# A change to a kernel

A Trainium2 kernel in raw Bass. Each change is traced through the code before it is run; then its result is given, and at the end why.

## The inputs

From the reference program:

~~~python
D_MODEL = 1024
BATCH = 1
SEQ = 256
DEPTH = 1
MLA_HEADS = 8
MLA_NOPE = 64
MLA_ROPE = 32
MLA_QK = MLA_NOPE + MLA_ROPE
MLA_V = 64
MLA_W = MLA_HEADS * MLA_V
MLA_Q_RANK = 256
MLA_KV_RANK = 128
ROPE_THETA = 10000.0
Q_BLOCK = 128
RWKV_HEADS = 8
RWKV_N = 64
RWKV_W = RWKV_HEADS * RWKV_N
DECAY_LORA = 64
AAA_LORA = 64
GATE_LORA = 128
MIX_W = MLA_W + RWKV_W
MLA_IN = MLA_Q_RANK + MLA_KV_RANK + MLA_ROPE
RWKV_IN = 3 * RWKV_W + DECAY_LORA + AAA_LORA + GATE_LORA
IN_W = MLA_IN + RWKV_IN
N_GROUPS = 4
EXPERTS_PER_GROUP = 8
N_EXPERTS = N_GROUPS * EXPERTS_PER_GROUP
TOP_K = 2
D_EXPERT = 256
NORM_EPS = 1e-6
LNX_EPS = 64e-5
DEPTH_2 = 2
A_HEADS = 8
A_NOPE = 64
A_ROPE = 32
A_KV_RANK = 128
A_V_DIM = 64
A_SCALE = (A_NOPE + A_ROPE) ** -0.5
IDX_HEADS = 8
IDX_DIM = 64
TOPK_MAX = 256
B_HEADS = 4
B_QK_DIM = 64
B_V_DIM = 2 * B_QK_DIM
C_HEADS = 16
C_GROUPS = 4
C_HPG = C_HEADS // C_GROUPS
C_DIM = 64
CMP_LEN = 32
CMP_STRIDE = 16
CMP_HIDDEN = 128
SEL_BLOCK = 64
SEL_TOPN = 16
def setup_inputs(seed=0):
    out = dict(first_inputs(seed))
    for name, value in second_inputs(seed + 1).items():
        if name != "x":
            out[name + "_2"] = value
    return out
def setup_inputs(seed=0):
    import zlib
    import numpy as np
    out = dict(_drawn_inputs(seed))
    spreads = {}
    factors = {'g_cq': 3.49,
     'rw_w2': 3.15,
     'rw_k_k': 4.184,
     'rw_k_a': 4.534,
     'rw_lnx_g': 2.893,
     'rw_lnx_b': 3.533,
     'b_group': 5.366,
     'b_expert': 4.38,
     'norm_mix_2': 5.955,
     'norm_ffn_2': 6.47,
     'norm_final_2': 8.102,
     'ev_kv_gain_2': 8.0,
     'ev_lambda_2': 7.837,
     'ev_subln_2': 8.0,
     'od_cmp_pe_2': 15.657}
    for name, (base, spread) in spreads.items():
        noise = np.random.default_rng([zlib.crc32(name.encode()), seed]).standard_normal(out[name].shape)
        drawn = base * np.exp(spread * noise) if base else spread * noise
        out[name] = __import__('jax').numpy.asarray(drawn.astype(out[name].dtype))
    for name, factor in factors.items():
        out[name] = (out[name] * factor).astype(out[name].dtype)
    return out
~~~

## The kernel

This version passes the check below. Parts that the changes do not touch are left out, as marked.

~~~python
import math
from collections import namedtuple
from contextlib import ExitStack
import numpy as np
import concourse.bass as bass
from concourse import mybir
ALU = mybir.AluOpType
ACT = mybir.ActivationFunctionType
AX_X = mybir.AxisListType.X
F32 = mybir.dt.float32
BF16 = mybir.dt.bfloat16
F16 = mybir.dt.float16
I32 = mybir.dt.int32
P = 128
SEQ = 256
TT = SEQ // P
D = 1024
KC = D // P
EPS = 1e-6
# ... lines 20 to 22 left out
W_SCALE = 64.0
# ... lines 24 to 36 left out
D_EXPERT = 256
CAP = 32
GROUP = P // CAP
# ... lines 40 to 45 left out
HALF = 64
# ... lines 47 to 52 left out
C_H, C_G, C_DIM = 16, 4, 64
CMP_LEN, CMP_STRIDE = 32, 16
N_CMP = SEQ // CMP_STRIDE - 1
CMP_KEYS = N_CMP + 1
# ... lines 57 to 59 left out
def shape_constants():
# ... lines 61 to 76 left out
    before = (i < j).astype(np.float32) - (i < half)
# ... lines 78 to 80 left out
    r, col = i % HALF, np.arange(HALF)[None, :]
# ... lines 82 to 108 left out
class Stage:
    def __init__(self, nc, name, names):
        self.nc, self.name, self.names = nc, name, names
    def __enter__(self):
        self.sems = [self.nc.alloc_semaphore(f"{self.name}_{n}") for n in self.names]
        return self.sems
    def __exit__(self, *exc):
        if exc[0] is None:
            self.nc.clear_and_free_semaphores(self.sems)
            self.nc.all_engine_barrier()
# ... lines 119 to 126 left out
        self.flat, self.at = flat, 0
# ... lines 128 to 130 left out
        own = self.flat[:, self.at:self.at + words]
# ... lines 132 to 137 left out
class Projection:
    NAMES = ["gain_in", "w0_in", "w1_in", "recips", "rstd", "normed", "turned", "high_T", "low_T", "hi_ready", "lo_ready", "product",
             "moved", "norm_link"]
    def __init__(self, nc, name, ctx, con, src, gain, w, tiles, y, first, late=None, rooms=None, ready=None):
        sb = lambda n, s, d=F32: ctx.enter_context(nc.sbuf_tensor(f"{name}_{n}", s, d))
        self.late, self.ready = late, ready
        big_sb = (lambda n, s, d=F32: rooms[n].take(s, d)) if rooms else sb
        self.nc, self.con, self.src, self.gain, self.w, self.tiles, self.y = nc, con, src, gain, w, tiles, y
# ... lines 146 to 221 left out
        link = Link(dve, self.norm_link)
# ... lines 223 to 247 left out
    def multiply(self, pe, k):
# ... lines 249 to 252 left out
        for term, (x, w) in enumerate(((self.sT_hi, self.w_hi), (self.sT_lo, self.w_hi), (self.sT_hi, self.w_lo))):
            if term == 2:
                pe.wait_ge(self.lo_ready, k + 1)
            for t in range(TT):
                for c in range(KC):
                    if k == 0 and t == 0 and term < 2:
                        pe.wait_ge(self.low_T if term else self.high_T, c + 1)
                    ins = self.nc.tensor.matmul(self.pY[:, slot, t, 0:n], x[:, c, t * P:(t + 1) * P], w[:, slot, c, 0:n],
                                                start=(term == 0 and c == 0), stop=(term == 2 and c == KC - 1),
                                                skip_group_check=True)
        ins.then_inc(self.product, 1)
    def move(self, act, k):
        at, n = self.tiles[k]
        act.wait_ge(self.product, k + 1)
        self.nc.scalar.activation(self.y[:, :, at:at + n], self.pY[:, k % 2, :, 0:n], ACT.Copy,
                                  scale=1.0 / W_SCALE).then_inc(self.moved, 1)
# ... lines 269 to 274 left out
def out_swiglu(nc, name, con, oT, w_out, wt, pairs_in, gain, n_blocks, w_gate, w_up, w_down, x, xn, start=(), last=None):
    NJ = D_EXPERT // P
    turns = (n_blocks - 1) // 2
    oT_hi, oT_lo = oT
    with ExitStack() as ctx:
        sb = lambda n, s, d=F32: ctx.enter_context(nc.sbuf_tensor(f"{name}_{n}", s, d))
        w_up32, w_down32 = sb("w_up32", [P, 2, 2, KC, D_EXPERT]), sb("w_down32", [P, 2, 2, D])
        wu_hi, wu_lo = (sb(n, [P, 2, 2, KC, D_EXPERT], F16) for n in ("wu_hi", "wu_lo"))
        wd_hi, wd_lo = (sb(n, [P, 2, NJ, D], F16) for n in ("wd_hi", "wd_lo"))
        wo_hi, wo_lo = (sb(n, [P, KC, D], F16) for n in ("wo_hi", "wo_lo"))
        hT_hi, hT_lo = (sb(n, [P, KC, SEQ], F16) for n in ("hT_hi", "hT_lo"))
        gated, hidden = sb("gated", [P, 2, NJ * SEQ]), sb("hidden", [P, 2, NJ * SEQ])
        h_hi, h_lo = (sb(n, [P, 2, NJ * SEQ], F16) for n in ("h_hi", "h_lo"))
        zeros = sb("zeros", [P, 512], BF16)
        gcol, st, halves = sb("gcol", [P, KC]), sb("st", [P, 3, TT]), sb("halves", [P, 2])
        end_row = sb("end_row", [P, D]) if last else None
        end_halves, end_st = sb("end_halves", [P, TT, 2]), sb("end_st", [P, 3, TT])
        pG = ctx.enter_context(nc.psum_tensor(f"{name}_pG", [P, 2, 512], F32))
        pU = ctx.enter_context(nc.psum_tensor(f"{name}_pU", [P, 2, 512], F32))
        pY = ctx.enter_context(nc.psum_tensor(f"{name}_pY", [P, TT, D], F32))
# ... lines 295 to 301 stand in the diff
                              "silu_done", "hidden_ready", "hidden_hi", "hidden_lo", "down_done", "summed", "vlink", "gate_in", "gate_hi",
                              "row_in", "x_final", "end_squares", "end_recips", "end_roots", "end_rows", "stored"]) as sems:
            (pair2_in, pair3_in, gain_in, wo_high, wo_low, out_done, x_added, x_squares, x_recips, x_roots, normed, xn_turned, hT_high,
             hT_low, up0_in, up1_in, down0_in, down1_in, zeroed, up_hi, up_lo, down_hi, down_lo, up_done, silu_done, hidden_ready, hidden_hi,
             hidden_lo, down_done, summed, vlink, gate_in, gate_hi, row_in, x_final, end_squares, end_recips, end_roots, end_rows,
# ... lines 307 to 318 left out
            with nc.Block(no_gpsimd_drain=True) as block:
                @block.sync
                def _(sp):
                    def load(e, s):
                        sp.wait_ge(up_lo, e + 1)
# ... lines 324 to 327 left out
                    for n, arrived in ((2, pair2_in), (3, pair3_in)):
                        sp.dma_start(wo32[n], wov[:, 2 * n:2 * n + 2, :]).then_inc(arrived, 16)
                    sp.dma_start(gcol[:], cols(gain)).then_inc(gain_in, 16)
                    sp.dma_start(w_up32[:, 0, 0, :, :], w_gate(0)).then_inc(gate_in, 16)
                    sp.sem_inc(up_in[0], 16)
                    sp.dma_start(w_up32[:, 0, 1, :, :], w_up(0)).then_inc(up_in[0], 16)
# ... lines 334 to 340 stand in the diff
                            load(i * 2 + s, s)
                    if n_blocks % 2:
                        load(n_blocks - 1, 0)
# ... lines 344 to 351 left out
                def _(act):
                    copy = lambda o, i, scale=1.0: nc.scalar.activation(o, i, ACT.Copy, scale=scale)
                    def split_up(e, s, turn):
                        act.wait_ge(up_in[s], turn * 32 + 32)
                        act.wait_ge(up_done, e + 1)
# ... lines 357 to 359 left out
                    def rest(e, s, turn):
                        act.wait_ge(up_done, e + 3)
                        act.wait_ge(hidden_ready, e + 1)
                        nc.scalar.activation(gated[:, s, :], pG[:, s, :], ACT.Silu, scale=1.0 / W_SCALE).then_inc(silu_done, 1)
                        act.wait_ge(down_done, e + 1)
                        act.wait_ge(down_in[s], turn * 16 + 16)
                        copy(wd_hi[:, s, :, :], w_down32[:, s, :, :], W_SCALE).then_inc(down_hi, 1)
                        act.wait_ge(hidden_ready, e + 3)
                        copy(h_hi[:, s, :], hidden[:, s, :]).then_inc(hidden_hi, 1)
                    def root(t):
                        act.wait_ge(x_recips, t + 1)
                        nc.scalar.activation(st[:, 2, t:t + 1], st[:, 1, t:t + 1], ACT.Sqrt).then_inc(x_roots, 1)
                        act.wait_ge(x_roots, t + 1)
                    def high_T(t):
                        for c in range(KC):
                            if c % 2 == 0:
                                act.wait_ge(xn_turned, KC // 2 * t + c // 2 + 1)
                            copy(hT_hi[:, c, t * P:(t + 1) * P], turned_of(t, c), gcol[:, c:c + 1]).then_inc(hT_high, 1)
                    act.wait_ge(pairs_in, 2 * 16)
# ... lines 379 to 385 stand in the diff
                    nc.scalar.activation(xn[:, 0, :], x[:, 0, :], ACT.Square, accum_out=st[:, 0, 0:1]).then_inc(x_squares, 1)
                    root(0)
                    copy(xn[:, 0, 0:512], x[:, 0, 0:512], st[:, 2, 0:1]).then_inc(normed, 1)
                    act.wait_ge(up_in[0], 32)
                    copy(wu_hi[:, 0, 1, :, :], w_up32[:, 0, 1, :, :], W_SCALE).then_inc(up_hi, 1)
                    act.wait_ge(gain_in, 16)
                    high_T(0)
                    for n in range(2):
                        own = slice(n * 512, (n + 1) * 512)
                        act.wait_ge(x_added, 3 + n)
                        nc.scalar.activation(xn[:, 1, own], x[:, 1, own], ACT.Square, accum_out=halves[:, n:n + 1]).then_inc(x_squares, 1)
                    root(1)
                    copy(xn[:, 1, 0:512], x[:, 1, 0:512], st[:, 2, 1:2]).then_inc(normed, 1)
                    high_T(1)
                    blocks_with_next(act, split_up, rest)
                    if last:
                        act.wait_ge(hidden_hi, n_blocks)
                        nc.scalar.activation(end_st[:, 2, :], st[:, 2, :], ACT.Sqrt)
                        for t in range(TT):
# ... lines 405 to 410 left out
                            nc.scalar.activation(end_st[:, 2, t:t + 1], end_st[:, 1, t:t + 1], ACT.Sqrt).then_inc(end_roots, 1)
                @block.vector
                def _(dve):
                    link = Link(dve, vlink)
                    def less(out, whole, scale, hi):
                        return nc.vector.scalar_tensor_tensor(out, whole, scale, hi, ALU.mult, ALU.subtract)
# ... lines 417 to 419 left out
                    def split_up(e, s, turn):
# ... lines 421 to 423 left out
                        ins.then_inc(up_lo, 1)
                    def rest(e, s, turn):
# ... lines 426 to 433 left out
                        less(h_lo[:, s, :], into, 1.0, h_hi[:, s, :]).then_inc(hidden_lo, 1)
# ... lines 435 to 439 left out
                    def x_recip(t):
                        link(nc.vector.tensor_scalar(st[:, 0, t:t + 1], st[:, 0, t:t + 1], 1.0 / D, EPS, ALU.mult, ALU.add))
                        nc.vector.reciprocal(st[:, 1, t:t + 1], st[:, 0, t:t + 1]).then_inc(x_recips, 1)
                    def low_T(t):
                        for c in range(KC):
                            dve.wait_ge(hT_high, t * KC + c // 2 * 2 + 2)
                            nc.vector.scalar_tensor_tensor(hT_lo[:, c, t * P:(t + 1) * P], turned_of(t, c), gcol[:, c:c + 1],
                                                           hT_hi[:, c, t * P:(t + 1) * P], ALU.mult, ALU.subtract).then_inc(hT_low, 1)
                    nc.vector.memset(zeros[:], 0.0).then_inc(zeroed, 1)
                    dve.sem_inc(hidden_ready, 2)
# ... lines 450 to 457 stand in the diff
                    split_one(0, 0)
                    dve.wait_ge(x_squares, 1)
                    x_recip(0)
                    dve.wait_ge(x_roots, 1)
                    nc.vector.tensor_scalar(xn[:, 0, 512:D], x[:, 0, 512:D], st[:, 2, 0:1], None, ALU.mult).then_inc(normed, 1)
                    dve.wait_ge(up_hi, 1)
                    split_one(0, 1).then_inc(up_lo, 1)
# ... lines 465 to 472 left out
                    nc.vector.tensor_scalar(xn[:, 1, 512:D], x[:, 1, 512:D], st[:, 2, 1:2], None, ALU.mult).then_inc(normed, 1)
                    low_T(1)
                    blocks_with_next(dve, split_up, rest)
                    def add_final(t):
                        for n in range(2):
                            own = x[:, t, n * 512:(n + 1) * 512]
                            dve.wait_ge(summed, 2 * t + n + 1)
                            nc.vector.scalar_tensor_tensor(own, pY[:, t, n * 512:(n + 1) * 512], 1.0 / W_SCALE, own, ALU.mult,
                                                           ALU.add).then_inc(x_final, 1)
                    def end_recip(t):
# ... lines 483 to 485 left out
                        nc.vector.reciprocal(end_st[:, 1, t:t + 1], end_st[:, 0, t:t + 1]).then_inc(end_recips, 1)
# ... lines 487 to 500 left out
                def _(pe):
# ... lines 502 to 506 left out
                    def turn(t, order):
                        pe.wait_ge(normed, order)
                        if t:
                            pe.wait_ge(hT_low, KC)
                        for c in range(KC):
                            ins = T.transpose(turned_of(t, c), xn[:, t, c::KC], con["identity"])
                            if c % 2:
                                ins.then_inc(xn_turned, 1)
                    def clear(t, n, order):
                        pe.wait_ge(x_added, order)
                        T.matmul(pY[:, t, n * 512:(n + 1) * 512], zeros[:, 0:P], zeros[:], start=True, stop=False, skip_group_check=True)
                    def up(e, s, turn):
                        pe.wait_ge(up_lo, e + 3)
                        for m, p in enumerate((pG, pU)):
                            for j in range(NJ):
                                n = 0
                                for c in range(KC):
                                    for w, h in ((wu_hi, hT_hi), (wu_hi, hT_lo), (wu_lo, hT_hi)):
                                        ins = T.matmul(p[:, s, j * SEQ:(j + 1) * SEQ], w[:, s, m, c, j::NJ], h[:, c, :], start=(n == 0),
# ... lines 526 to 531 stand in the diff
                        return T.matmul(pY[:, t, half * 512:(half + 1) * 512], h[:, s, at:at + P], w[:, s, j, half * 512:(half + 1) * 512],
                                        start=False, stop=stop, skip_group_check=True)
                    def down(e, s, turn):
                        pe.wait_ge(down_lo, e + 3)
                        pe.wait_ge(hidden_lo, e + 1)
                        for t in range(TT):
                            for j in range(NJ):
# ... lines 539 to 542 left out
                    def last_down(e, s):
                        pe.wait_ge(down_lo, e + 3)
                        pe.wait_ge(hidden_lo, e + 1)
                        for t in range(TT):
                            for half in range(2):
                                for j in range(NJ):
                                    for n in range(3):
                                        ins = down_one(s, t, j, half, n, j == NJ - 1 and n == 2)
                                ins.then_inc(summed, 1)
# ... lines 552 to 562 stand in the diff
                    for n in range(2):
                        for c in range(KC):
                            for term in range(3):
                                ins = project(1, c, n, term, c == 0 and term == 0, c == KC - 1 and term == 2)
# ... lines 567 to 578 stand in the diff
                        up(i * 2 + 2, 0, i + 1)
                        down(i * 2 + 1, 1, i)
                    if n_blocks % 2 == 0:
                        up(n_blocks - 1, 1, turns)
# ... lines 583 to 585 left out
MOE_NAMES = ["up0_in", "up1_in", "down0_in", "down1_in", "weight0_in", "weight1_in", "zeroed", "up_hi", "up_lo", "down_hi", "down_lo",
             "up_done", "silu_done", "hidden_ready", "hidden_hi", "hidden_lo", "down_done", "summed", "vlink", "x_turned", "pick_turned",
             "x_hi", "x_lo", "wT_out", "stored", "ring_in"]
X_ORDER = [(t, half) for half in range(2) for t in range(TT)]
def all_experts(nc, con, keep, w_gate, w_up, w_down, scratch, x, ring, slots, pB, sems, x_summed):
    (up0_in, up1_in, down0_in, down1_in, weight0_in, weight1_in, zeroed, up_hi, up_lo, down_hi, down_lo, up_done, silu_done,
     hidden_ready, hidden_hi, hidden_lo, down_done, summed, vlink, x_turned, pick_turned, x_hi, x_lo, wT_out, stored, ring_in) = sems
    up_in, down_in, weight_in = [up0_in, up1_in], [down0_in, down1_in], [weight0_in, weight1_in]
    NJ = D_EXPERT // P
# ... lines 595 to 600 left out
    hT_hi, hT_lo = (room.take([P, KC, SEQ], F16) for _ in range(2))
    wT = room.take([P, SEQ])[0:N_EXPERTS]
    wu_hi, wu_lo = (room.take([P, 2, 2, KC, D_EXPERT], F16) for _ in range(2))
# ... lines 604 to 608 left out
    pG, pU = pB[:, 0:2, :], pB[:, 2:4, :]
# ... lines 610 to 667 left out
    def vector(dve):
# ... lines 669 to 673 left out
        def less(out, whole, scale, hi):
            return nc.vector.scalar_tensor_tensor(out, whole, scale, hi, ALU.mult, ALU.subtract)
# ... lines 676 to 709 left out
    def tensor(pe):
# ... lines 711 to 716 left out
        def up(e, s, turn):
            pe.wait_ge(up_lo, e + 3)
            for m, p in enumerate((pG, pU)):
                for j in range(NJ):
                    n = 0
                    for c in range(KC):
                        for w, h in ((wu_hi, hT_hi), (wu_hi, hT_lo), (wu_lo, hT_hi)):
                            ins = nc.tensor.matmul(p[:, s, j * SEQ:(j + 1) * SEQ], w[:, s, m, c, j::NJ],
                                                   h[:, c, :], start=(n == 0), stop=(n == 3 * KC - 1))
                            n += 1
            ins.then_inc(up_done, 1)
# ... lines 728 to 777 left out
def ring_load(views, slots, sources, n):
    turn, at = divmod(n, 3 * GROUP)
# ... lines 780 to 786 left out
def few_experts(nc, con, keep, views, slots, sources, x, h, y, room, small, pB, sems, x_summed, select):
    (used, gathered, h_ready, pick_split, slots_turned, slots_ready, silu_done, hidden_ready, hidden_turned, hidT_ready, y_left, y_right,
     scattered, summed, vlink, weights_summed, weighted, half_down, last_in, selected) = sems
    NJ = D_EXPERT // P
# ... lines 791 to 798 left out
    pG, pU, pD = pB[:, 0, :], pB[:, 1, :], pB[:, 2:4, :]
# ... lines 800 to 814 left out
        sp.wait_ge(used, max(n for n in range(N_LOADS) if plan[n][0] in WT_SLOTS) // GROUP + 1)
# ... lines 816 to 839 left out
        link = Link(dve, vlink)
# ... lines 841 to 882 left out
    def tensor(pe):
        ident = con["identity"]
# ... lines 885 to 916 left out
        def up(g, kind, into):
            wait_slots(g, kind)
            for c in range(KC):
                if kind == 0 and c % 4 == 0:
                    pe.wait_ge(h_ready, 2 * g + 1 + c // 4)
                for i in range(GROUP):
                    held = views[plan[(g * 3 + kind) * GROUP + i][0]]
                    ins = nc.tensor.matmul(into[i * CAP:(i + 1) * CAP, 0:D_EXPERT],
                                           h[:, c, i * CAP:(i + 1) * CAP],
                                           held[:, c * D_EXPERT:(c + 1) * D_EXPERT],
                                           start=(c == 0), stop=(c == KC - 1))
            ins.then_inc(used, 1)
        def down(g, halves=range(2)):
# ... lines 930 to 1007 left out
class FirstTiles:
    def __init__(self, stack, nc, ring, more, keep):
        sb = lambda n, s: stack.enter_context(nc.sbuf_tensor(f"rw_{n}", s, F32))[:]
# ... lines 1011 to 1034 left out
        halves = lambda x: [chunk(x[:, n * 512:(n + 1) * 512]) for n in range(2)]
# ... lines 1036 to 1038 left out
        self.wo_hi = [chunk(turned[:, c * 512:(c + 1) * 512]) for c in range(4)] + halves(line(self.a)) + halves(line(self.rd))
        self.wo_lo = halves(grid(self.A64)) + [chunk(self.mu[:, n * 512:(n + 1) * 512]) for n in range(2)] + halves(grid(self.Ws)) + \
            [chunk(self.prev[:, t, 2 * RW_W:3 * RW_W]) for t in range(TT)]
        self.st = sb("st", [P, 3, TT, RW_H])
# ... lines 1043 to 1065 left out
        at = lo - MLA_IN
# ... lines 1067 to 1074 left out
        sb = lambda n, s, d=F32: ctx.enter_context(nc.sbuf_tensor("fi_" + n, s, d))
# ... lines 1076 to 1162 left out
                    link(nc.gpsimd.tensor_copy(marks[:, P:3 * P], con["counting"]))
# ... lines 1164 to 1452 left out
def first_mix(nc, con, m, out, low, shifted, x, wt, w, ring, views, slots, expert, h, scratch, keep, start):
# ... lines 1454 to 1458 left out
    prev, mu, lora, row, work, kkd, st = m.prev, m.mu, m.lora, m.row, m.work, m.kkd, m.st
    sig, a, g, X64, XT64, A64, Ws = m.sig, m.a, m.g, m.X64, m.XT64, m.A64, m.Ws
    feat = m.feat[:, :, MLA_IN:IN_W]
    with ExitStack() as ctx:
        sb = lambda n, s: ctx.enter_context(nc.sbuf_tensor(f"rw_{n}", s, F32))
# ... lines 1464 to 1474 left out
        pB = ctx.enter_context(nc.psum_tensor("rw_pB", [P, 8, 512], F32))
        wide = lambda n: work[:, n * TT * RW_W:(n + 1) * TT * RW_W].rearrange("p (t n) -> p t n", t=TT)
        decay, undo, before, tmp = (wide(n) for n in range(4))
        AEBF = work[:].rearrange("p (n c) -> p n c", n=HT)
        off = [x[:].rearrange("p k (h c) -> p k h c", h=RW_H) for x in (a, rd)]
        rhs, U, sq = sig, lora, kkd
# ... lines 1481 to 1501 left out
        NL = N_GROUPS + N_EXPERTS
# ... lines 1503 to 1508 left out
        bias, logits = sb("bias", [P, NL]), sb("logits", [P, TT, NL])
# ... lines 1510 to 1526 left out
        with Stage(nc, "rw", RW_NAMES + TAIL_NAMES + ["few_" + n for n in FEW_NAMES] + ["moe_" + n for n in MOE_NAMES]) as sems:
# ... lines 1528 to 1554 left out
            with nc.Block(no_gpsimd_drain=True) as block:
# ... lines 1556 to 1612 left out
                    def turn(t):
                        pe.wait_ge(fed, t + 1)
                        for j in range(HP):
                            for q, x in enumerate((kkd, rd, bd, kd)):
                                ins = T.transpose(pB[:, TURN_BANKS[j], q * P:(q + 1) * P], x[:, t, j * P:(j + 1) * P],
                                                  con["identity"])
                            ins.then_inc(turned, 1)
# ... lines 1620 to 1893 left out
                def _(act):
                    copy = lambda o, i, scale=1.0: nc.scalar.activation(o, i, ACT.Copy, scale=scale)
                    def exps_of(u):
# ... lines 1897 to 1900 left out
                        for i in range(2):
                            for t, c0, nk in SPAN:
                                ins = nc.scalar.activation(E[:, at, i, c0:c0 + nk], scores(u)[:, i, c0:c0 + nk], ACT.Exp,
                                                           bias=low_max[:, at, t, i:i + 1], scale=m.nrq[:, 0, t, 2 * u + i:2 * u + i + 1],
                                                           accum_out=den[:, u, t, i:i + 1])
                        ins.then_inc(exped, 1)
                    def right(u):
                        act.wait_ge(probs_turned, u + 1)
                        if u >= 2:
                            act.wait_ge(summed, u - 1)
                        copy(ET[:, u % 2, 1, :], pB[:, P_BANK[1], 0:NCOL]).then_inc(probs_right, 1)
# ... lines 1912 to 1964 left out
                    def wo_high(c):
# ... lines 1966 to 2045 left out
                def _(dve):
# ... lines 2047 to 2180 left out
                    def wo_low(c):
# ... lines 2182 to 2301 left out
        sb = lambda n, s, d=F32: stack.enter_context(nc.sbuf_tensor("ev_" + n, s, d))
# ... lines 2303 to 2307 left out
def even_in(nc, con, x, xn, norm, w_in, y, first, e, low, kv_gain, w_uk, w_uv, lam, subln):
    n_tiles = len(EVEN_TILES)
    with ExitStack() as ctx:
        sb = lambda n, s: ctx.enter_context(nc.sbuf_tensor("ei_" + n, s, F32))
# ... lines 2312 to 2327 left out
        with Stage(nc, "in2", Projection.NAMES + side) as sems:
# ... lines 2329 to 2332 left out
            with nc.Block(no_gpsimd_drain=True) as block:
# ... lines 2334 to 2477 left out
                def _(pe):
                    ident = con["identity"]
                    def turn(into, source):
                        for t in range(TT):
                            ins = nc.tensor.transpose(into[:, t * P:(t + 1) * P], source(t), ident)
                        return ins
# ... lines 2484 to 2543 left out
                    for n in range(4):
                        ins = turn(half(2 + n // 2, n % 2), lambda t: y[:, t, 2024 + n * P:2024 + (n + 1) * P])
                    ins.then_inc(kb_turned, 1)
def even_attention(nc, con, y, e, low, outT, start):
    units = 8
    with ExitStack() as ctx:
        sb = lambda n, s, d=F32: ctx.enter_context(nc.sbuf_tensor(f"ea_{n}", s, d))
        low_max = sb("low_max", [P, 2, 2, TT])
        den = sb("den", [P, 2, 2, TT])
# ... lines 2553 to 2559 stand in the diff
        pT = ctx.enter_context(nc.psum_tensor("ea_pT", [P, 2, 512], F32))
# ... lines 2561 to 2570 stand in the diff
                def _(sp):
                    for into, source, arrived in start:
                        sp.dma_start(into, source).then_inc(arrived, 16)
                @block.scalar
                def _(act):
                    def exps(u):
                        act.wait_ge(least, u + 1)
                        if u >= 2:
                            act.wait_ge(probs_turned, u - 1)
# ... lines 2580 to 2584 left out
                        ins.then_inc(exped, 1)
                    def right(u):
                        act.wait_ge(probs_turned, u + 1)
                        if u >= 2:
                            act.wait_ge(summed, u - 1)
                        nc.scalar.activation(ET[:, u % 2, 1, :], pT[:, 1, 0:NCOL], ACT.Copy).then_inc(probs_right, 1)
                    def high(u):
                        act.wait_ge(summed, u + 1)
                        into = dT[:, u, :] if is_diff(u) else outT[0][:, u - 4, :]
                        nc.scalar.activation(into, pO[:, u % 2, 0:SEQ], ACT.Copy).then_inc(high_out, 1)
                    act.wait_ge(sums, 1)
                    nc.scalar.activation(s[:], s[:], ACT.Exp).then_inc(lam_exps, 1)
# ... lines 2597 to 2602 stand in the diff
                            high(u - 2)
# ... lines 2604 to 2614 stand in the diff
                    nc.scalar.activation(outT[0][:, 4:8, :], dT[:], ACT.Copy).then_inc(high_out, 1)
                @block.vector
                def _(dve):
                    link = Link(dve, vlink)
                    def smallest(u):
                        dve.wait_ge(scored, u + 1)
                        if u >= 2:
                            dve.wait_ge(exped, u - 1)
                        for t, c0, nk in SPAN:
                            ins = nc.vector.tensor_reduce(low_max[:, u % 2, :, t], pS[:, u % 2, :, c0:c0 + nk], AX_X,
                                                          ALU.min)
                        ins.then_inc(least, 1)
                    def weigh(u):
                        dve.wait_ge(exped, u + 1)
# ... lines 2629 to 2632 left out
                        for i in range(2):
# ... lines 2634 to 2640 left out
                            if is_diff(u) and i == 0:
                                link(ins)
                        ins.then_inc(weighed, 1)
                    def left(u):
                        dve.wait_ge(probs_turned, u + 1)
                        if u >= 2:
                            dve.wait_ge(summed, u - 1)
                        nc.vector.tensor_copy(ET[:, u % 2, 0, :], pT[:, 0, 0:NCOL]).then_inc(probs_left, 1)
                    def rest(u):
# ... lines 2650 to 2655 stand in the diff
                    dve.wait_ge(lam_exps, 1)
                    link(nc.vector.tensor_tensor(neg[:], s[:, 1:2], s[:, 0:1], ALU.subtract))
                    link(nc.vector.tensor_scalar(neg[:], neg[:], -LAM_INIT, None, ALU.add))
                    link(nc.vector.tensor_scalar(col[:], e.subln[:], 1.0 - LAM_INIT, None, ALU.mult))
                    smallest(1)
                    weigh(0)
                    for u in range(units):
                        if u + 2 < units:
                            smallest(u + 2)
# ... lines 2665 to 2679 stand in the diff
                    dve.wait_ge(high_out, units + 1)
                    nc.vector.tensor_tensor(outT[1][:, 4:8, :], dT[:], outT[0][:, 4:8, :], ALU.subtract).then_inc(low_out, 1)
                @block.tensor
                def _(pe):
                    ident = con["identity"]
                    def score(u):
                        at = u % 2
                        if u >= 2:
                            pe.wait_ge(exped, u - 1)
                        for i in range(2):
                            if is_diff(u):
# ... lines 2691 to 2693 left out
                            else:
                                nc.tensor.matmul(pS[:, at, i, 0:NCOL], low[:, 0, :], e.chosen[:], start=True, stop=False,
                                                 skip_group_check=True)
# ... lines 2697 to 2710 left out
                    def turn(u):
                        pe.wait_ge(weighed, u + 1)
                        if u > 0:
                            pe.wait_ge(probs_left, u)
                        if u > 4:
                            pe.wait_ge(probs_right, u - 4)
                        for i in range(1 if is_diff(u) else 2):
                            for k, at in enumerate(blocks):
                                ins = nc.tensor.transpose(pT[:, i, k * P:(k + 1) * P], E[:, u % 2, i, at:at + P], ident)
                        ins.then_inc(probs_turned, 1)
                    def add_values(u):
                        pe.wait_ge(probs_left, u + 1)
                        if not is_diff(u):
                            pe.wait_ge(probs_right, u - 3)
                        if u >= 2:
                            if is_diff(u - 2):
                                pe.wait_ge(high_out, u - 1)
                            else:
                                pe.wait_ge(low_out, u - 5)
                        for kb, c0, nq in ((0, 0, SEQ), (1, P, P)):
# ... lines 2731 to 2734 left out
                            else:
                                for i in range(2):
                                    own = slice(i * 64, (i + 1) * 64)
                                    at = (u - 4) * P + i * 64
                                    ins = nc.tensor.matmul(pO[own, u % 2, c0:c0 + nq], e.v[:, kb, at:at + 64],
                                                           ET[:, u % 2, i, kb * SEQ:kb * SEQ + nq], start=(kb == 0),
                                                           stop=(kb == 1), skip_group_check=True)
                        ins.then_inc(summed, 1)
                    score(0)
                    score(1)
                    for u in range(units):
                        if u + 2 < units:
                            score(u + 2)
                        turn(u)
# ... lines 2749 to 2766 stand in the diff
ODD_TILES = [(1024, 256), (1280, 256), (0, 256), (256, 256), (512, 256), (768, 256), (1536, 256), (2048, 256),
             (1792, 256), (2304, 304)]
X_WIDTH = C_G * SEQ
# ... lines 2770 to 2772 left out
        sb = lambda n, s: stack.enter_context(nc.sbuf_tensor("od_" + n, s, F32))
# ... lines 2774 to 2776 left out
def odd_in(nc, con, x, norm, w_in, y, first, o, pe_emb, w1, w2):
    n_tiles = len(ODD_TILES)
    n_cols = C_G * PER_G + 1
    with ExitStack() as ctx:
        sb = lambda n, s: ctx.enter_context(nc.sbuf_tensor("oi_" + n, s, F32))
# ... lines 2782 to 2786 left out
        bias, hidK, hidV = sb("bias", [P, 2]), sb("hidK", [P, C_G, CMP_KEYS]), sb("hidV", [P, C_G, 2, CMP_KEYS])
# ... lines 2788 to 2793 left out
        with Stage(nc, "in3", Projection.NAMES + side) as sems:
# ... lines 2795 to 2798 left out
            with nc.Block(no_gpsimd_drain=True) as block:
# ... lines 2800 to 2910 left out
                def _(pe):
                    ident = con["identity"]
# ... lines 2913 to 2964 left out
def sparse_attention(nc, con, y, o, low, outT, start):
# ... lines 2966 to 2968 left out
    with ExitStack() as ctx:
        sb = lambda n, s, d=F32: ctx.enter_context(nc.sbuf_tensor(f"nsa_{n}", s, d))
# ... lines 2971 to 2981 left out
        pS = ctx.enter_context(nc.psum_tensor("nsa_pS", [P, 2, 2, 512], F32))
# ... lines 2983 to 2988 left out
        with Stage(nc, "nsa", ["scored", "least", "exped", "weighed", "probs_turned",
# ... lines 2990 to 2993 left out
            with nc.Block(no_gpsimd_drain=True) as block:
# ... lines 2995 to 2999 left out
                def _(act):
# ... lines 3001 to 3011 left out
                    def right(u):
                        act.wait_ge(probs_turned, u + 1)
                        if u >= 2:
                            act.wait_ge(summed, u - 1)
                        nc.scalar.activation(ET[:, u % 2, 1, :], pT[:, 1, 0:NCOL], ACT.Copy).then_inc(probs_right, 1)
# ... lines 3017 to 3106 left out
                def _(pe):
                    ident = con["identity"]
                    def score(u):
# ... lines 3110 to 3116 left out
                        for t, c0, nk in SPAN:
                            for i in range(2):
                                own = slice(i * C_DIM, (i + 1) * C_DIM)
                                ins = nc.tensor.matmul(pS[:, u % 2, i, c0:c0 + nk], qT[own, n, t * P:(t + 1) * P],
                                                       kT[own, b, n // per_group, 0:nk], start=False, stop=True,
                                                       skip_group_check=True)
                        ins.then_inc(scored, 1)
                    def turn(u):
                        pe.wait_ge(weighed, u + 1)
                        if u > 0:
                            pe.wait_ge(probs_left, u)
                            pe.wait_ge(probs_right, u)
                        for i in range(2):
                            for k, (t, kb, at) in enumerate(blocks):
                                ins = nc.tensor.transpose(pT[:, i, k * P:(k + 1) * P], E[:, u % 2, i, at:at + P], ident)
                        ins.then_inc(probs_turned, 1)
# ... lines 3133 to 3155 left out
                    for n in range(PAIRS):
                        for t in range(TT):
                            for i in range(2):
# ... lines 3159 to 3161 left out
                                ins = nc.tensor.matmul(pT[:, i, at:at + CMP_KEYS], qT[own, n, t * P:(t + 1) * P],
                                                       kcT[own, g * CMP_KEYS:(g + 1) * CMP_KEYS], start=True, stop=True,
                                                       skip_group_check=True)
# ... lines 3165 to 3184 left out
def hybrid_kernel(nc, a, out):
# ... lines 3186 to 3190 left out
    with ExitStack() as ctx:
        sb = lambda n, s, d=F32: ctx.enter_context(nc.sbuf_tensor(n, s, d))
# ... lines 3193 to 3195 left out
        con = {n: t[:] for n, t in con_t.items()}
# ... lines 3197 to 3232 left out
        def out_ffn(out_name, w_out, name, layer, oT, start=(), last=None):
            up = lambda m: (lambda e: m[layer].rearrange("(p c) n -> p c n", p=P)[:, :, bass.ds(e * D_EXPERT, D_EXPERT)])
# ... lines 3235 to 3281 left out
~~~

## The check

Each version is built for the chip and then run in the instruction-level simulator with its race detector on. The run must end, and the outputs must be finite and agree with the reference within bounds. A version can fail by a data race, a semaphore race, a deadlock, NaN or inf, wrong values, a read of memory that it has not written, or a refusal by the build. The simulator fills memory that was never written with NaN and refuses most reads of bytes that still belong to an earlier tile.

## Change 1, to the kernel above

~~~diff
--- before.py
+++ after.py
@@ -295,7 +295,10 @@
         wo32 = [pair_of(wt, 0), pair_of(wt, 1)] + [w_up32[:, 1, n].rearrange("p c n -> p (c n)").rearrange("p (c n) -> p c n", c=2)
                                                    for n in range(2)]
         wov = w_out.rearrange("(c p) n -> p c n", p=P)
-        turned_of = lambda t, c: (pG, pU)[c // 4][:, c // 2 % 2, t * SEQ + c % 2 * P:t * SEQ + (c % 2 + 1) * P]
+        steps_of = lambda n: [slice(0, 1), slice(1, 2)] if n == 0 else [slice(0, 2)]
+        steps_to = lambda n: n + min(n, 1)
+        turned_of = lambda t, c: (pG, pU)[c // 4][:, 1, c % 4 * P:(c % 4 + 1) * P] if t else \
+            (pG, pU)[c // 4][:, c // 2 % 2, c % 2 * P:(c % 2 + 1) * P]
         with Stage(nc, name, ["pair2_in", "pair3_in", "gain_in", "wo_hi", "wo_lo", "out_done", "x_added", "x_squares", "x_recips", "x_roots",
                               "normed", "xn_turned", "hT_high", "hT_low",
                               "up0_in", "up1_in", "down0_in", "down1_in", "zeroed", "up_hi", "up_lo", "down_hi", "down_lo", "up_done",
@@ -334,7 +337,7 @@
                     sp.dma_start(w_down32[:, 0, :, :], w_down(0)).then_inc(down_in[0], 16)
                     if last:
                         sp.dma_start(end_row[:], spread(last[0])).then_inc(row_in, 16)
-                    sp.wait_ge(wo_low, KC // 2)
+                    sp.wait_ge(wo_low, steps_to(KC // 2))
                     load(1, 1)
                     with sp.Fori(1, n_blocks // 2) as i:
                         for s in range(2):
@@ -379,7 +382,8 @@
                     for n in range(KC // 2):
                         if n >= 2:
                             act.wait_ge((pair2_in, pair3_in)[n - 2], 16)
-                        copy(wo_hi[:, 2 * n:2 * n + 2, :], wo32[n], W_SCALE).then_inc(wo_high, 1)
+                        for own in steps_of(n):
+                            copy(wo_hi[:, 2 * n:2 * n + 2, :][:, own, :], wo32[n][:, own, :], W_SCALE).then_inc(wo_high, 1)
                     act.wait_ge(gate_in, 16)
                     copy(wu_hi[:, 0, 0, :, :], w_up32[:, 0, 0, :, :], W_SCALE).then_inc(gate_hi, 1)
                     act.wait_ge(x_added, 2)
@@ -450,8 +454,10 @@
                     dve.sem_inc(up_lo, 2)
                     dve.sem_inc(down_lo, 2)
                     for n in range(KC // 2):
-                        dve.wait_ge(wo_high, n + 1)
-                        less(wo_lo[:, 2 * n:2 * n + 2, :], wo32[n], W_SCALE, wo_hi[:, 2 * n:2 * n + 2, :]).then_inc(wo_low, 1)
+                        for i, own in enumerate(steps_of(n)):
+                            dve.wait_ge(wo_high, steps_to(n) + i + 1)
+                            less(wo_lo[:, 2 * n:2 * n + 2, :][:, own, :], wo32[n][:, own, :], W_SCALE,
+                                 wo_hi[:, 2 * n:2 * n + 2, :][:, own, :]).then_inc(wo_low, 1)
                     add_out(0, 0, 1)
                     add_out(0, 1, 1)
                     dve.wait_ge(gate_hi, 1)
@@ -526,6 +532,16 @@
                                                        stop=(n == 3 * KC - 1))
                                         n += 1
                         ins.then_inc(up_done, 1)
+                    def up_tile(p, m, t):
+                        own = slice(t * P, (t + 1) * P)
+                        for j in range(NJ):
+                            n = 0
+                            for c in range(KC):
+                                for w, h in ((wu_hi, hT_hi), (wu_hi, hT_lo), (wu_lo, hT_hi)):
+                                    ins = T.matmul(p[:, 0, j * SEQ + t * P:j * SEQ + (t + 1) * P], w[:, 0, m, c, j::NJ], h[:, c, own],
+                                                   start=(n == 0), stop=(n == 3 * KC - 1), skip_group_check=True)
+                                    n += 1
+                        return ins
                     def down_one(s, t, j, half, n, stop):
                         h, w = ((h_hi, wd_hi), (h_hi, wd_lo), (h_lo, wd_hi))[n]
                         at = j * SEQ + t * P
@@ -552,11 +568,12 @@
                     pe.sem_inc(up_done, 2)
                     pe.sem_inc(down_done, 2)
                     for k in range(KC // 2):
-                        pe.wait_ge(wo_high, k + 1)
                         for term in range(3):
-                            if term == 2:
-                                pe.wait_ge(wo_low, k + 1)
                             for c in (2 * k, 2 * k + 1):
+                                if term == 0:
+                                    pe.wait_ge(wo_high, steps_to(k) + min(c - 2 * k + 1, len(steps_of(k))))
+                                if term == 2:
+                                    pe.wait_ge(wo_low, steps_to(k) + min(c - 2 * k + 1, len(steps_of(k))))
                                 for n in range(2):
                                     ins = project(0, c, n, term, c == 0 and term == 0, c == KC - 1 and term == 2)
                     ins.then_inc(out_done, 1)
@@ -567,12 +584,17 @@
                         ins.then_inc(out_done, 1)
                         if n == 0:
                             turn(0, 2)
+                    pe.wait_ge(up_lo, 3)
+                    pe.wait_ge(hT_low, KC)
+                    up_tile(pG, 0, 0)
+                    turn(1, 4)
+                    up_tile(pU, 1, 0)
                     pe.wait_ge(zeroed, 1)
                     for t, n in ((0, 0), (0, 1), (1, 0), (1, 1)):
                         clear(t, n, 2 * t + n + 1)
-                    turn(1, 4)
                     pe.wait_ge(hT_low, TT * KC)
-                    up(0, 0, 0)
+                    up_tile(pG, 0, 1)
+                    up_tile(pU, 1, 1).then_inc(up_done, 1)
                     with pe.Fori(0, turns) as i:
                         up(i * 2 + 1, 1, i)
                         down(i * 2, 0, i)
@@ -2553,7 +2575,7 @@
         part = sb("part", [P, 2, 2, TT])
         E = sb("E", [P, 2, 2, NCOL])
         ET = sb("ET", [P, 2, 2, NCOL])
-        st = sb("st", [P, 3, 8])
+        eps = sb("eps", [P, 1])
         prod, s, neg, col = sb("prod", [P, 2, 64]), sb("s", [P, 2]), sb("neg", [P, 1]), sb("col", [P, 1])
         dT, sq = sb("dT", [P, 4, SEQ]), sb("sq", [P, 4, SEQ])
         pS = ctx.enter_context(nc.psum_tensor("ea_pS", [P, 2, 2, 512], F32))
@@ -2561,10 +2583,11 @@
         pO = ctx.enter_context(nc.psum_tensor("ea_pO", [P, 2, 512], F32))
         blocks = [0, P, 2 * P]
         is_diff = lambda u: u < 4
-        with Stage(nc, "ea", ["less_ready", "rooted", "spread_out", "sums", "lam_exps", "scored", "least", "exped", "weighed", "probs_turned", "probs_left",
+        in_halves = lambda x: x[:].rearrange("p (a b) n -> p a (b n)", a=2)
+        with Stage(nc, "ea", ["eps_set", "rooted", "sums", "lam_exps", "scored", "least", "exped", "weighed", "probs_turned", "probs_left",
                               "probs_right", "summed", "high_out", "low_out", "squared", "squares_summed", "scaled",
                               "vlink"]) as sems:
-            (less_ready, rooted, spread_out, sums, lam_exps, scored, least, exped, weighed, probs_turned, probs_left, probs_right, summed, high_out,
+            (eps_set, rooted, sums, lam_exps, scored, least, exped, weighed, probs_turned, probs_left, probs_right, summed, high_out,
              low_out, squared, squares_summed, scaled, vlink) = sems
             with nc.Block(no_gpsimd_drain=True) as block:
                 @block.sync
@@ -2597,6 +2620,8 @@
                     exps(0)
                     exps(1)
                     for u in range(units):
+                        if not is_diff(u):
+                            right(u)
                         if u + 2 < units:
                             exps(u + 2)
                         if u >= 2:
@@ -2604,11 +2629,10 @@
                         if u == 5:
                             act.wait_ge(high_out, 4)
                             nc.scalar.activation(sq[:], dT[:], ACT.Square, scale=P ** -0.5).then_inc(squared, 1)
-                        if not is_diff(u):
-                            right(u)
                         if u == 6:
-                            act.wait_ge(less_ready, 1)
-                            nc.scalar.activation(st[:, 2, :], st[:, 1, :], ACT.Sqrt).then_inc(rooted, 1)
+                            act.wait_ge(eps_set, 1)
+                            act.wait_ge(squares_summed, 1)
+                            nc.scalar.activation(in_halves(sq), pS[:, 0], ACT.Sqrt, bias=eps[:, 0:1]).then_inc(rooted, 1)
                     high(units - 2)
                     high(units - 1)
                     act.wait_ge(scaled, 1)
@@ -2650,6 +2674,7 @@
                         dve.wait_ge(high_out, u + 1)
                         nc.vector.tensor_tensor(outT[1][:, u - 4, :], pO[:, u % 2, 0:SEQ], outT[0][:, u - 4, :],
                                                 ALU.subtract).then_inc(low_out, 1)
+                    nc.vector.memset(eps[:], EPS).then_inc(eps_set, 1)
                     link(nc.vector.tensor_tensor(prod[:], e.lam[:, 0::2, :], e.lam[:, 1::2, :], ALU.mult))
                     nc.vector.tensor_reduce(s[:], prod[:], AX_X, ALU.add).then_inc(sums, 1)
                     smallest(0)
@@ -2665,15 +2690,12 @@
                         if u + 1 < units:
                             weigh(u + 1)
                         left(u)
-                        if u == 6:
-                            dve.wait_ge(squares_summed, 1)
-                            link(nc.vector.tensor_scalar(st[:, 0, :], pS[:, 0, 0, 0:8], EPS, None, ALU.add))
-                            nc.vector.reciprocal(st[:, 1, :], st[:, 0, :]).then_inc(less_ready, 1)
+                        if u == 7:
+                            dve.wait_ge(rooted, 1)
+                            link(nc.vector.reciprocal(sq[:], sq[:]))
                         if u >= 6:
                             rest(u - 2)
-                    dve.wait_ge(spread_out, 1)
-                    halves = dT[:].rearrange("p (a b) n -> p a (b n)", a=2)
-                    nc.vector.scalar_tensor_tensor(halves, halves, col[:, 0:1], pS[:, 0], ALU.mult,
+                    nc.vector.scalar_tensor_tensor(in_halves(dT), in_halves(dT), col[:, 0:1], in_halves(sq), ALU.mult,
                                                    ALU.mult).then_inc(scaled, 1)
                     rest(units - 2)
                     rest(units - 1)
@@ -2749,18 +2771,10 @@
                         if u == 6:
                             pe.wait_ge(squared, 1)
                             pe.wait_ge(exped, 7)
-                            for n in range(8):
-                                ins = nc.tensor.matmul(pS[:, 0, 0, n:n + 1], sq[:, n // 2, n % 2 * P:(n % 2 + 1) * P],
-                                                       con["counting"][:, P:P + 1], start=True, stop=True,
-                                                       skip_group_check=True)
+                            for n in range(2):
+                                ins = nc.tensor.matmul(pS[:, 0, n, :], con["counting"][:, P:2 * P], in_halves(sq)[:, n, :], start=True,
+                                                       stop=True, skip_group_check=True)
                             ins.then_inc(squares_summed, 1)
-                        if u == 7:
-                            pe.wait_ge(rooted, 1)
-                            for n in range(8):
-                                at = n % 4 * P
-                                ins = nc.tensor.transpose(pS[:, 0, n // 4, at:at + P],
-                                                          st[:, 2, n:n + 1].broadcast_to([P, P]), ident)
-                            ins.then_inc(spread_out, 1)
                         if u > 0:
                             add_values(u - 1)
                     add_values(units - 1)
~~~

### Trace

1. The diff in its order.
 - `turned_of`: the t=1 transposes move to slot 1 of `pG` and `pU`, four chunks per slot. For t=0 it is unchanged.
 - `steps_of`, `steps_to`, and the loops on ACT, DVE, PE and SP: `wo_high` and `wo_low` now count 5 steps instead of 4, since pair 0 is split in two.
 - `up_tile`: block 0's up product goes token tile by token tile into slot 0 of `pG` and `pU`.
 - PE main line: `up_tile(pG, 0, 0)`, `turn(1, 4)`, `up_tile(pU, 1, 0)`, the clears, then the t=1 tiles with `up_done`.
 - Even attention: `st` becomes `eps`; `less_ready` and `spread_out` go, `eps_set` comes.
 - ACT calls `right(u)` earlier and takes Sqrt of `pS[:, 0]` into `sq`.
 - DVE takes the reciprocal of `sq` at u=7 and multiplies by it.
 - PE sums squares with two matmuls of 512 columns, and the spreading transposes go.

2. The `wo` counts. `steps_to` gives 0, 2, 3, 4, 5 for n=0..4. ACT increments twice for n=0, then once for each of n=1, 2, 3, so 5 in all. DVE waits for 1, 2, 3, 4, 5. PE at k=0 waits 1 for c=0 and 2 for c=1. At k=1 both chunks wait 2+min(.,1)=3, and at k=3 they wait 5. SP waits `steps_to(KC // 2)`=5 before reloading. The slices `[:, own, :]` cover chunk 0, chunk 1, then both. The printed counts agree.

3. `up_tile` in slot 0. Could it overwrite t=0 transposes still being read? For t=0, c=0,1 lie in `pG[:, 0, 0:256]` and c=4,5 in `pU[:, 0, 0:256]`. PE first does `pe.wait_ge(hT_low, KC)`. `low_T(0)`'s last step waits for `hT_high` 8, so eight increments mean that both engines have finished with t=0. The same wait covers the halves of `hT_hi` and `hT_lo` being read, and `up_lo` 3 is two from `dve.sem_inc(up_lo, 2)` plus one from `split_one(0, 1)`. Closed.

4. Accumulation in slot 0. Each `(j, t)` group takes 24 matmuls in a row, and the next group's `start` comes only after it ends. The Trainium skill's PSUM page says that the first matmul of a group clears written-bits over its bank, not data, so finished columns keep their sums. `up_done` is raised once, on the last matmul of `up_tile(pU, 1, 1)`, after every other tile. Since PE matmuls complete in program order, `silu` sees everything.

5. Now `turn(1, 4)`. For t=1, chunks c=0..3 go to `(pG)[:, 1, 0:512]` and c=4..7 to `pU[:, 1, 0:512]`. A slot of 512 fp32 is 2 KiB, one bank. Overwriting t=0's chunks 2, 3, 6, 7 is safe, by `pe.wait_ge(hT_low, KC)` in `turn`.

6. What of the readers of t=1 while PE goes on? `turn` raises `xn_turned` at every odd c. With t=0 having given 4, c=1 makes it 5. `high_T(1)` waits `KC // 2 * 1 + 0 + 1` = 5 and then copies `turned_of(1, 0)`, in `pG` slot 1. PE meanwhile goes straight to c=2 and c=3, writing `pG[:, 1, 256:512]`, the same bank and the same 128 partitions. The only waits inside `turn` stand before its loop, so nothing orders PE's c=2,3 against ACT's c=0,1. The pair c=4,5 against c=6,7 repeats this in `pU` slot 1. Before the change, c=0,1 was in `pG` slot 0 and c=2,3 in slot 1, so each increment released a whole bank.

7. The second reader. `low_T(1)` waits `hT_high >= 8 + c // 2 * 2 + 2`, which is 10 for c=0. At 10 ACT has copied c=0,1 and moves on to c=2, in the same `pG` bank that DVE now reads for c=0. ACT's copy of c=2 needs only `xn_turned` 6. So ACT and DVE read one bank with nothing between them. The old layout put that next pair in another bank.

8. Does disjointness of columns save it? The PSUM page says that two different engines on one bank and quadrant at once collide whether or not the bytes overlap, reads against reads included, and that the hardware does not arbitrate. The check counts a PSUM bank conflict as a data race. The old `turn(1)` already waited for `hT_low` although its columns 256:512 were disjoint from t=0's, which is bank ordering. This suspicion stays open and is a fault.

9. Neighbours on PE. `up_tile(pU, 1, 0)` writes `pU` slot 0 while the t=1 readers use slot 1 of each tensor, another bank. The clears touch `pY`, each behind its own `x_added` value. `pe.wait_ge(hT_low, TT * KC)` stands before the t=1 tiles and hence before `up(1, 1)` writes slot 1. Closed.

10. Could the new PE order block? `up_lo` 3 needs `up_hi` 1, which needs DMA and ACT. `hT_low` 8 needs `turn(0, 2)`, already issued. Both `out_done` increments of t=1 come before the new waits, so `normed` 4 can be reached. No printed cycle.

11. Even attention, slot 0 of `pS`. PE at u=6 waits `squared` 1 and `exped` 7, so exps(6), the last reader of slot 0's scores, is over; score(7) and exps(7) use slot 1. Two matmuls of N=512 each fill one bank, `pS[:, 0, 0]` and `pS[:, 0, 1]`. ACT waits `eps_set` and `squares_summed` before reading both, and writes `sq` only after PE's reads. The lines filling `counting[:, P:2 * P]` are left out; the old code used its first column to sum.

12. Moving `right(u)` up. ACT u=4: `right(4)` needs `probs_turned` 5 and `summed` 3; PE gives the latter at u=3 and turn(4) needs `weighed` 5, which rests on exps(4), issued at ACT u=2. ACT u=5: `right(5)` needs `probs_turned` 6 and `summed` 4, both met by PE before it waits for `squared`. ACT u=6: `right(6)` needs 7 and 5, given by PE turn(6) and add_values(4). ACT u=7 needs 8 and 6. No cycle.

13. DVE at u=7: `rooted` comes from ACT u=6, which needs only `squares_summed`. The linked reciprocal precedes the final multiply, which has three SBUF operands of shape [P, 2, 512] plus `col`. add_values(6) waits `low_out` 1 from rest(4) at DVE u=6, and add_values(7) waits 2 from rest(5), after the reciprocal. `high_out` still ends at 9. The result is 1/sqrt(mean+EPS), as before. Closed.

14. Weighing. The counts and the attention rewrite hold on the printed lines. The unordered pair is PE's transposes of c=2,3 against ACT's copies of c=0,1 in `pG` slot 1, followed by ACT against DVE in that bank. The semaphores permit it on every run of `turn(1)`. The expected failure is a PSUM bank conflict; what remains in doubt is whether the detector flags disjoint columns of one bank.

Verdict before the run: it fails with a data race (chance of passing: 22 in 100).

### Result

The version failed with a data race.

~~~text
PsumBankConflict: PSUM bank conflict (core 0): Activation READ(ffn2_pG) and the earlier PE WRITE(ffn2_pG) both use PSUM bank 1, partitions 0-31, and nothing orders them: the earlier instruction is PE instruction #3247 and engine Activation is only synchronized with PE instructions through #3245.
Prior Instruction I-7178 :  PE Matmult out=[dt.float32@ffn2_pG_set+896:[[1024, 128], [1, 128]]] in=[dt.float32@con_identity_set:[[128, 128], [1, 128]], dt.float32@mix_set+1027:[[2048, 128], [8, 128]]] start_tensor_calc=True stop_tensor_calc=True is_transpose=True tile_size=(128, 128) tile_position=(0, 0)  update:S[ffn2_xn_turned]++1
Current Instruction I-6802 : ACT Activation wait:S[ffn2_xn_turned]>=5 out=[dt.float16@ffn2_hT_hi_set+128:[[2048, 128], [1, 128]]] in=[dt.float32@ffn2_pG_set+512:[[1024, 128], [1, 128]], 0, dt.float32@ffn2_gcol_set:[[8, 128], [1, 1]], 0] func=ActivationFunctionType.Copy  update:S[ffn2_hT_high]++1
~~~

## Trying a fix

Step 6 found it: the ACT copy waiting `ffn2_xn_turned` >= 5 reads `ffn2_pG` from element 512, while PE #3247 writes element 896 (c=3) in bank 1. Step 7 adds DVE. Both readers need waits counted per four-chunk bank, which keeps the slot 1 layout.

~~~diff
--- before.py
+++ after.py
@@ -376,6 +376,6 @@
                     def high_T(t):
                         for c in range(KC):
-                            if c % 2 == 0:
-                                act.wait_ge(xn_turned, KC // 2 * t + c // 2 + 1)
+                            if c % (2 + 2 * t) == 0:
+                                act.wait_ge(xn_turned, KC // 2 * t + c // 2 + 1 + t)
                             copy(hT_hi[:, c, t * P:(t + 1) * P], turned_of(t, c), gcol[:, c:c + 1]).then_inc(hT_high, 1)
                     act.wait_ge(pairs_in, 2 * 16)
@@ -447,5 +447,5 @@
                     def low_T(t):
                         for c in range(KC):
-                            dve.wait_ge(hT_high, t * KC + c // 2 * 2 + 2)
+                            dve.wait_ge(hT_high, t * KC + c // (2 + 2 * t) * (2 + 2 * t) + 2 + 2 * t)
                             nc.vector.scalar_tensor_tensor(hT_lo[:, c, t * P:(t + 1) * P], turned_of(t, c), gcol[:, c:c + 1],
                                                            hT_hi[:, c, t * P:(t + 1) * P], ALU.mult, ALU.subtract).then_inc(hT_low, 1)
~~~

For t=1 ACT now waits 6 and 8, so PE has left each bank; DVE waits 12 and 16, so ACT has left it. For t=0 the values are unchanged. The maxima equal the increments given, and PE waits for neither reader inside `turn(1, 4)`, so no cycle arises. The remaining risk is a hidden fault in a later stage or in left-out lines, such as the ones filling `counting`; the printed orders appear closed. Chance of passing: 88 in 100.

The patched version passed the check.

With both hunks the check reports no conflict, and the slot 1 layout and `up_tile` are kept; no chip ran it. On the printed code the ACT hunk orders the reported pair, and the DVE hunk orders DVE's reads after ACT's copies in the same bank. It cures the fault. The DVE hunk was not tested alone. ACT gives up overlapping its copies with PE's next pair in one bank, and DVE with ACT's. "PE waits for neither reader inside `turn(1, 4)`" overlooks `pe.wait_ge(hT_low, KC)`, which counts only t=0 reads there.

## Why change 1 failed

The deciding rule is in the message and in the Trainium skill's PSUM page: two engines on one bank and quadrant collide even at disjoint columns, and the chip does not arbitrate. Before the change, `c // 2 % 2` gave each pair released by an increment a bank that the next pair does not use. If the accesses meet in time, a chip raises `PSUM_COLLISION` and reads can return wrong data.

The trace in hindsight. Step 6 decided it. The result settles the doubt left in step 14: the detector does flag disjoint columns of one bank. Step 7's second pair, ACT's copy of c=2 against DVE's read of c=0, was never reported, since the check stopped at the first conflict; the patched version orders it by the wait on `hT_high` for 12. The rewritten attention, the `wo` counts and ACT's earlier `right(u)`, closed in steps 2, 11, 12 and 13, remain in the patched version, which passed. Step 11 left the fill of `counting` to unprinted lines. Step 13's "needs only `squares_summed`" is too narrow, since ACT also waits for `eps_set` there, as step 11 says; DVE raises it at its start, so the step's conclusion holds.

To carry over. When PSUM chunks are repacked, check that each wait that admits an engine to a bank and quadrant also covers the other engines' accesses still under way there, whether the semaphore counts or the layout see to it; disjoint columns do not separate two engines.
